# A change to a kernel

A Trainium2 kernel in raw Bass for eight cores. Each change is traced through the code before it is run; then its result is given, and at the end why.

## The inputs

From the reference program:

~~~python
D_MODEL = 1024
BATCH = 8
SEQ = 4096
DEPTH = 2
D_MIX = D_MODEL
D_A = D_MIX // 2
D_B = D_MIX - D_A
CHUNK = 128
H_A = 4
HD_A = D_A // H_A
H_B = 4
HD_B = D_B // H_B
CONV_W = 31
D_FF = 4 * D_MODEL
IN_COLS = 2 * D_A + 2 * D_B
EPS = 1e-6
def setup_inputs(seed: int = 0) -> dict:
    key = jax.random.key(seed)
    ks = jax.random.split(key, 20)
    f32 = jnp.float32
    nrm = lambda k, shape, scale: jax.random.normal(k, shape, f32) * scale
    return {
        "x": jax.random.normal(ks[0], (BATCH, SEQ, D_MODEL), f32),
        "norm1_g": 1.0 + nrm(ks[1], (DEPTH, D_MODEL), 0.05),
        "w_in": nrm(ks[2], (DEPTH, D_MODEL, IN_COLS), D_MODEL ** -0.5),
        "sgu_ln_g": 1.0 + nrm(ks[3], (DEPTH, D_A), 0.05),
        "sgu_ln_b": nrm(ks[4], (DEPTH, D_A), 0.02),
        "sgu_w": nrm(ks[5], (DEPTH, H_A, CHUNK, CHUNK), CHUNK ** -0.5),
        "sgu_b": 1.0 + nrm(ks[6], (DEPTH, H_A, CHUNK), 0.1),
        "conv_w": nrm(ks[7], (DEPTH, CONV_W, D_B), CONV_W ** -0.5),
        "conv_b": nrm(ks[8], (DEPTH, D_B), 0.02),
        "conv_ln_g": 1.0 + nrm(ks[9], (DEPTH, D_B), 0.05),
        "conv_ln_b": nrm(ks[10], (DEPTH, D_B), 0.02),
        "w_out": nrm(ks[11], (DEPTH, D_MIX, D_MODEL), D_MIX ** -0.5),
        "norm2_g": 1.0 + nrm(ks[12], (DEPTH, D_MODEL), 0.05),
        "w_ff1": nrm(ks[13], (DEPTH, D_MODEL, D_FF), D_MODEL ** -0.5),
        "w_ff2": nrm(ks[14], (DEPTH, D_FF, D_MODEL), D_FF ** -0.5),
        "final_g": 1.0 + nrm(ks[15], (D_MODEL,), 0.05),
    }
~~~

## The kernel

This version passes the check below. Parts that the changes do not touch are left out, as marked.

~~~python
import numpy as np
from contextlib import ExitStack
import concourse.bass as bass
import concourse.mybir as mybir
from concourse.bass_utils import run_bass_kernel_spmd
F32 = mybir.dt.float32
BF16 = mybir.dt.bfloat16
AF = mybir.ActivationFunctionType
ALU = mybir.AluOpType
AX = mybir.AxisListType
D = 1024
T = 4096
TB = 1024
NB = T // TB
DFF = 4096
EPS = 1e-6
NSLOT = 8
KW = 31
PH = 4
NM = TB // PH
NQ = (KW - 1 + PH - 1) // PH + 1
HALO = NQ - 1
NS = NQ * PH
O_G1, O_G2, O_GF, O_SLG, O_SLB, O_CB, O_CG, O_CBE = 0, 16, 32, 40, 48, 56, 88, 120
NPV = 152
T_WS, T_BIAS, T_TAP = 0, 1024, 2048
NPT = 2048 + 32 * NS
LI = 2
SLOTS = 8
FILLS = [("wi", 2), ("wi", 3), ("wi", 1), ("wi", 0)] + [("tap", g) for g in range(4)] + [("wo", 0), ("wo", 1)]
SEVEN = FILLS[:]
# ... lines 32 to 35 left out
KEPT_NO = {f: k for k, f in enumerate(FILLS)}
V_BANK = (0, 1, 3, 1, 0, 1, 4, 5)
MEAN_BANK = (2, 0, 3, 3)
VAR_BANK = (2, 6)
U_BANK = ((2, 3), (3, 7), (7, 6), (0, 1))
SGU_BANK = ((1, 5), (4, 2), (5, 3), (2, 5))
OUT_BANK = (4, 0, 7, 6, 2, 1, 3)
def seven(i, q):
    return i >= LI and q in (1, 2)
def fills_of(i):
    return SEVEN if i >= LI else FILLS
ALL_FILLS = [(i, f) for i in range(LI * NB) for f in fills_of(i)]
PLACE = {key: n for n, key in enumerate(ALL_FILLS)}
def slot_of(i, *fill):
    return PLACE[(i, fill)] % SLOTS
def done_with(i, fill):
    kind = fill[0]
    if kind == "wi":
        return {2: ("proj", i, 1, 3), 3: ("proj", i, 1, 3), 1: ("v", i, 7), 0: ("u", i, 3, 1)}[fill[1]]
    if kind == "tap":
        return ("conv", i, fill[1])
    if kind == "wo":
        return ("wout", i, 1, 4 * fill[1] + 3)
    if kind in ("w1", "s"):
        return ("product", "p3", i, fill[1], 3) if seven(i, fill[1]) else ("ff1", i, fill[1], 1, 4 * fill[2] + 3)
    return ("ff2", i, fill[1], 1, 4 * fill[2] + 3)
def fill_before(i, *fill):
    n = PLACE[(i, fill)] - SLOTS
    return ALL_FILLS[n] if n >= 0 else None
def slot_before(i, *fill):
    prior = fill_before(i, *fill)
    return done_with(*prior) if prior else None
def following(na, nb):
    out = [[] for _ in range(na)]
    ia = ib = 0
    while ia < na or ib < nb:
        if ib >= nb or (ia < na and ia * nb <= ib * na):
            ia += 1
        else:
            out[ia - 1].append(ib)
            ib += 1
    return out
class Counts:
    def __init__(self, nc, stack, known):
        self.nc, self.stack, self.known = nc, stack, known
        self.handle, self.value, self.now = {}, {}, {}
    def sem(self, kind):
        if kind not in self.handle:
            self.handle[kind] = self.stack.enter_context(self.nc.semaphore("s_" + kind))
        return self.handle[kind]
    def tick(self, kind, *key, by=1):
        self.value[kind] = self.value.get(kind, 0) + by
        self.now[(kind,) + key] = self.value[kind]
        return self.sem(kind), by
    def dma(self, kind, *key):
        return self.tick(kind, *key, by=16)
class Waits:
    def __init__(self, engine, counts):
        self.engine, self.counts, self.seen = engine, counts, {}
    def wait_ge(self, kind, *key):
        v = self.counts.known.get((kind,) + key)
        if v is None:
            assert not self.counts.known, (kind,) + key
            return
        if self.seen.get(kind, 0) < v:
            self.engine.wait_ge(self.counts.sem(kind), v)
            self.seen[kind] = v
def build_once(known):
    nc = bass.Bass("TRN2", target_bir_lowering=False)
    xT = nc.dram_tensor("xT", [D, T], F32, kind="ExternalInput").ap()
    w_in = nc.dram_tensor("w_in", [2 * D, 2048], F32, kind="ExternalInput").ap()
    w_out = nc.dram_tensor("w_out", [2 * D, D], F32, kind="ExternalInput").ap()
    w_ff1 = nc.dram_tensor("w_ff1", [2 * D, DFF], F32, kind="ExternalInput").ap()
    w_ff2 = nc.dram_tensor("w_ff2", [2 * DFF, D], F32, kind="ExternalInput").ap()
    pv_d = nc.dram_tensor("pv", [128, NPV], F32, kind="ExternalInput").ap()
    pt_d = nc.dram_tensor("pt", [128, NPT], F32, kind="ExternalInput").ap()
    outT = nc.dram_tensor("outT", [D, T], F32, kind="ExternalOutput").ap()
    tapd = nc.dram_tensor("tapd", [8, 128, 4096], BF16, kind="Internal").ap()
    spd = nc.dram_tensor("spd", [4, PH, 128, NM], BF16, kind="Internal").ap()
    gad = nc.dram_tensor("gad", [4, PH, 128, NM], BF16, kind="Internal").ap()
    wbd = nc.dram_tensor("wbd", [LI, len(FILLS), 128, 4096], BF16, kind="Internal").ap()
    ssd = nc.dram_tensor("ssd", [LI, 4, 2, 128, 4096], BF16, kind="Internal").ap()
    st = ExitStack()
    C = Counts(nc, st, known)
    def sb(name, shape, dt):
        return st.enter_context(nc.sbuf_tensor(name, shape, dt))
    X = sb("X", [128, 8, TB], F32)
    H = sb("H", [128, 8, TB], BF16)
    MIX = sb("MIX", [128, 8, TB], BF16)
    U = sb("U", [128, 4, TB], BF16)
    VN = sb("VN", [128, 8, 512], BF16)
    Fb = sb("F", [128, 2, 8, 512], BF16)
    GP = sb("GP", [128, 4, PH, HALO + NM], BF16)
    TAIL = sb("TAIL", [128, 2, 4, PH, HALO], BF16)
    SIG = sb("SIG", [128, 2, 512], F32)
    RT = sb("RT", [128, 2, 512], F32)
    SQ = sb("SQ", [128, 2, 1024], BF16)
    CS = sb("CS", [128, 2, NM], BF16)
    NSD = sb("NSD", [128, 2, 512], F32)
    W = sb("W", [128, SLOTS, 8, 512], BF16)
    TP8 = sb("TP8", [128, 32, 128], BF16)
    NSF = sb("NSF", [128, 512], F32)
    PV = sb("PV", [128, NPV], F32)
    TAPS = sb("TAPS", [128, 32, NS], BF16)
    MASK = sb("MASK", [128, 32], BF16)
    WM = sb("WM", [128, 8, 128], BF16)
    ADD = sb("ADD", [128, 8, 128], F32)
    ONESB = sb("ONESB", [128, 128], BF16)
    SEL = sb("SEL", [128, 128], BF16)
    ONESJ = sb("ONESJ", [128, 128], BF16)
    NEGJ = sb("NEGJ", [128, 128], BF16)
    CBS = sb("CBS", [128, 8], F32)
    CBC = sb("CBC", [128, 32], F32)
    ST = sb("ST", [128, 8, 6], F32)
    MV = sb("MV", [128, 8, 2], F32)
    SDV = sb("SDV", [128, 8], F32)
    RV = sb("RV", [128, 8], F32)
    EPSC = sb("EPSC", [128, 1], F32)
    WARM = sb("WARM", [128, 1], F32)
    PSA = st.enter_context(nc.psum_tensor("ps", [128, 4096], F32))
    def bank(b, n=1):
        return PSA[:, b * 512:(b + n) * 512]
# ... lines 158 to 162 left out
    PT = F_f32[:, 0:NPT]
    NJF = F_f32[:, NPT:NPT + 128]
    def gv(tc):
        return F_f32[:, tc * 512:(tc + 1) * 512]
    def cc_buf(gi):
        return (MIX_f32[:, 0:1024], MIX_f32[:, 1024:2048], SIGf, NSDf)[gi]
    def tsl(tt):
        return slice(tt * 512, (tt + 1) * 512)
    def chunks(ap):
        return ap.rearrange("p (c j m) -> p c j m", c=4, j=PH)
    def phases(ap):
        return ap.rearrange("p j (c m) -> p c j m", c=4)
    def mixv(kc, tt):
        return MIX[:, kc, :].rearrange("p (j m) -> p j m", j=PH)[:, :, tt * 128:(tt + 1) * 128]
    def pvc(off, i):
        return PV[:, off + i: off + i + 1]
    def xs(dc, tt):
        return X[:, dc, tsl(tt)]
    def ms(dc, tt):
        return MIX_f32[:, dc * 512:(dc + 1) * 512]
    def sqbuf(name, dc):
        return X2[:, dc, :] if name == "u" else VN[:, dc, :]
    def sqfirst(name):
        flat = (U if name == "u" else VN)[:].rearrange("p a b -> p (a b)")
        return flat[:, 0:1024].bitcast(F32)
    SQ_F32 = SQ[:].rearrange("p a b -> p (a b)").bitcast(F32)
    def sqpart(name, dc):
        return sqfirst(name) if dc == 0 else SQ_F32[:, (dc % 2) * 512:(dc % 2) * 512 + 512]
    def half(slot, k):
        return W[:, slot, 4 * k:4 * k + 4, :].rearrange("p a b -> p (a b)")
    VNf = VN[:].rearrange("p a b -> p (a b)")
    GPf = GP[:].rearrange("p a b c -> p (a b c)")
    def product(name):
        return (VNf[:, 0:2048], VNf[:, 2048:4096], GPf[:, 0:2048], GPf[:, 2048:4096])[name - 1]
    def part(name, j):
        return {"p1": SQ_F32[:, (j % 2) * 512:(j % 2) * 512 + 512], "u2": SIG[:, j % 2, :], "u3": RT[:, j % 2, :],
                "rc": NSD[:, j % 2, :]}[name]
    def f_event(i, q, tt, hc):
        return ("fa" if seven(i, q) and (tt or hc >= 4) else "f", i, q, tt, hc)
    def added(i, n, tt):
        return tt == 1 if n == "n2" else n == "nf" or i % LI > 0
    NADD = 4
    def tapflat(slot):
        return W[:, slot, :, :].rearrange("p a b -> p (a b)")
    def mean_ap(gi):
        return RT[:, gi // 2, (gi % 2) * NM:(gi % 2 + 1) * NM]
    relu_slots = [SIG[:, 0, :], SIG[:, 1, :], RT[:, 0, :], RT[:, 1, :]]
    NL = LI * NB
    def place(i):
        return i // LI, i % LI
    def is_last(i):
        return i % LI == LI - 1
    def has_more(i):
        return is_last(i) and i + 1 < NL
    def carry_of(i):
        if i == 0:
            return []
        if i % LI:
            return [("ss1", 1), ("h1", 8)]
        return [("fs", 1), ("fx", 10), ("xr", 8)]
    def expand(parts):
        return [(n, k) for n, c in parts for k in range(c)]
    def tensor_program():
        pe, on = nc.tensor, Waits(nc.tensor, C)
        emptied = {}
        turn = {"banks": [0, 1, 2, 3, 4, 5], "k": 0}
        def set_banks(banks):
            turn["banks"], turn["k"] = banks, 0
        def next_bank():
            b = turn["banks"][turn["k"] % len(turn["banks"])]
            turn["k"] += 1
            return b
        def claim(b, *by):
            if b in emptied:
                on.wait_ge(*emptied[b])
            emptied[b] = by
        def weights_in(i, *fill):
            if i == 0 and fill[0] == "wi" and fill[1] >= 2:
                return
            if fill[0] == "tap":
                if i >= LI:
                    on.wait_ge("tapld%d" % fill[1], i)
                return
            on.wait_ge("w%d" % slot_of(i, *fill), i, fill)
        def norm_sum(i, n, tt, buf):
            b = 6 + tt
            claim(b, "ln", i, n, tt)
            first = NADD if added(i, n, tt) else 0
            for dc in range(first, 8):
                if dc == first and first:
                    on.wait_ge("sqadd", i, n, tt, NADD)
                else:
                    on.wait_ge("sq", i, n, tt, dc)
                mm = pe.matmul(bank(b), lhsT=ONESB[:], rhs=sqbuf(buf, dc), start=(dc == first), stop=(dc == 7))
            mm.then_inc(*C.tick("ss", i, n, tt))
        def gated(i, tt, gi):
            sv, sg = slot_of(i, "wi", 2), slot_of(i, "wi", 3)
            weights_in(i, "wi", 2)
            weights_in(i, "wi", 3)
# ... lines 262 to 274 left out
        def gated_first(tt):
            sv, sg = slot_of(0, "wi", 2), slot_of(0, "wi", 3)
            for gi in range(3):
                proj_banks[(0, tt, gi)] = (2 * gi, 2 * gi + 1)
# ... lines 279 to 289 left out
        def v_mm(i, tc):
            s = slot_of(i, "wi", 1)
            weights_in(i, "wi", 1)
            b = V_BANK[tc]
            claim(b, "gv", i, tc)
            for dc in range(8):
                on.wait_ge("h", i, "n1", tc // 4, dc)
                mm = pe.matmul(bank(b), lhsT=H[:, dc, tc * 128:(tc + 1) * 128], rhs=W[:, s, dc, :],
                               start=(dc == 0), stop=(dc == 7))
            mm.then_inc(*C.tick("v", i, tc))
        def u_mm(i, cc, tt):
            s = slot_of(i, "wi", 0)
            weights_in(i, "wi", 0)
            b = U_BANK[cc][tt]
            claim(b, "ug", i, cc, tt)
            for dc in range(8):
                mm = pe.matmul(bank(b), lhsT=W[:, s, dc, cc * 128:(cc + 1) * 128], rhs=H[:, dc, tsl(tt)],
                               start=(dc == 0), stop=(dc == 7))
            mm.then_inc(*C.tick("u", i, cc, tt))
        def conv_mm(i, gi):
            l = i % LI
            tapf = tapflat(slot_of(i, "tap", gi))
            weights_in(i, "tap", gi)
            on.wait_ge("spread%d" % gi, i)
            on.wait_ge("halo", i)
            b0 = 4 + 2 * (gi % 2)
            for a in range(PH):
# ... lines 317 to 319 left out
                if i < LI:
                    on.wait_ge("taps", i, gi, a)
                    on.wait_ge("tap8", i, gi)
                o = bank(b)[:, (a % 2) * NM:(a % 2 + 1) * NM]
# ... lines 324 to 328 left out
        def conv_mean(i, gi):
            b = MEAN_BANK[gi]
            claim(b, "cmean", i, gi)
            on.wait_ge("csum", i, gi)
            pe.matmul(bank(b)[:, 0:NM], lhsT=NEGJ[:], rhs=CS[:, gi % 2, :], start=True,
                      stop=True).then_inc(*C.tick("mean", i, gi))
        def conv_var(i, pair):
            b = VAR_BANK[pair]
            claim(b, "cln", i, pair)
            for k in range(2):
                on.wait_ge("csq", i, 2 * pair + k)
                for a in range(PH):
                    mm = pe.matmul(bank(b)[:, k * NM:(k + 1) * NM], lhsT=ONESJ[:],
                                   rhs=SQ[:, k, a * NM:(a + 1) * NM], start=(a == 0), stop=(a == PH - 1))
            mm.then_inc(*C.tick("var", i, pair))
        def sgu_mm(i, h, cg):
            l = i % LI
            b = SGU_BANK[h][cg]
            claim(b, "sgu1", i, h, cg)
            for k in range(4):
                tc = cg * 4 + k
                on.wait_ge("vn", i, tc)
                mm = pe.matmul(bank(b)[:, k * 128:(k + 1) * 128], lhsT=VN[:, tc, h * 128:(h + 1) * 128],
                               rhs=WM[:, l * 4 + h, :], start=True, stop=True)
            mm.then_inc(*C.tick("sgu", i, h, cg))
        def wout_mm(i, tt, dco, b, kcs):
            s = slot_of(i, "wo", dco // 4)
            weights_in(i, "wo", dco // 4)
            for kc in kcs:
# ... lines 358 to 366 left out
        def wout_whole(i, tt, dco):
            b = next_bank()
            claim(b, "xo", i, tt, dco)
            wout_mm(i, tt, dco, b, range(8))
        def ff1_mm(i, q, tt, hc):
            s = slot_of(i, "w1", q, hc // 4)
            weights_in(i, "w1", q, hc // 4)
            b = next_bank()
            claim(b, "f", i, q, tt, hc)
            ff1_bank[(i, q, tt, hc)] = b
            for dc in range(8):
                on.wait_ge("h", i, "n2", tt, dc)
                mm = pe.matmul(bank(b), lhsT=W[:, s, dc, (hc % 4) * 128:(hc % 4 + 1) * 128], rhs=H[:, dc, tsl(tt)],
                               start=(dc == 0), stop=(dc == 7))
            mm.then_inc(*C.tick("ff1", i, q, tt, hc))
        def seven_quarter(i, q):
            w = [slot_of(i, "w1", q, 0), slot_of(i, "w1", q, 1), slot_of(i, "s", q, 0), slot_of(i, "s", q, 1)]
            banks = [next_bank() for _ in range(6)]
            seven_bank[(i, q)] = banks
            def of(slot, k, j):
                return [W[:, slot, 4 * k + kc, j * 128:(j + 1) * 128] for kc in range(4)]
            def tile(k, tt):
                return [H[:, 4 * k + kc, tsl(tt)] for kc in range(4)]
            def summed(name):
                return [product(name)[:, kc * 512:(kc + 1) * 512] for kc in range(4)]
            def multiply(kind, j, b, lhs, rhs, start):
                for kc in range(4):
                    mm = pe.matmul(bank(b), lhsT=lhs[kc], rhs=rhs[kc], start=start and kc == 0,
                                   stop=kc == 3, skip_group_check=True)
                mm.then_inc(*C.tick("product", kind, i, q, j))
            def p1(j):
                claim(banks[3 * (j % 2)], "f", i, q, 0, j)
                multiply("p1", j, banks[3 * (j % 2)], of(w[0], 0, j), tile(0, 0), True)
            def p6(j):
                claim(banks[3 * (j % 2) + 1], "combined", "c21", i, q, j)
                multiply("p6", j, banks[3 * (j % 2) + 1], of(w[2], 1, j), summed(2), True)
            def p5(j):
                claim(banks[3 * (j % 2) + 2], "combined", "c12", i, q, j)
                multiply("p5", j, banks[3 * (j % 2) + 2], of(w[2], 0, j), summed(1), True)
            def p2(j):
                on.wait_ge("p1c", i, q, j)
                multiply("p2", j, banks[3 * (j % 2)], of(w[0], 1, j), tile(1, 0), False)
            def p7(j):
                on.wait_ge("combined", "u2", i, q, j)
                multiply("p7", j, banks[3 * (j % 2) + 1], of(w[3], 0, j), summed(3), False)
            def p4(j):
                on.wait_ge("combined", "u3", i, q, j)
                multiply("p4", j, banks[3 * (j % 2) + 1], of(w[1], 1, j), summed(4), False)
            def p3(j):
                on.wait_ge("combined", "c22", i, q, j)
                multiply("p3", j, banks[3 * (j % 2) + 2], of(w[3], 1, j), tile(1, 1), False)
# ... lines 418 to 445 left out
        def ff2_part(i, q, tt, dco, b, hcs, first, final):
            s = slot_of(i, "w2", q, dco // 4)
            weights_in(i, "w2", q, dco // 4)
            for hc in hcs:
                on.wait_ge(*f_event(i, q, tt, hc))
                mm = pe.matmul(bank(b), lhsT=W[:, s, hc, (dco % 4) * 128:(dco % 4 + 1) * 128], rhs=Fb[:, tt, hc, :],
                               start=first and hc == hcs[0], stop=final and hc == hcs[-1])
            if final:
                mm.then_inc(*C.tick("ff2", i, q, tt, dco))
                ff2_bank[(i, q, tt, dco)] = b
        def ff2_mm(i, q, tt, dco):
            b = next_bank()
            claim(b, "xf", i, q, tt, dco)
            ff2_part(i, q, tt, dco, b, (0, 1, 2, 4, 5, 6, 3, 7) if seven(i, q) else range(8), True, True)
# ... lines 460 to 569 left out
    def side_of(i):
        if not is_last(i):
            return expand([("none", 1), ("ss0", 1), ("h0", 8)])
        return expand([("none", 1), ("fs", 1), ("fx", 10)] + ([("sq1", 8), ("ss1", 1)] if has_more(i) else []))
    def scalar_program():
        act, on = nc.scalar, Waits(nc.scalar, C)
# ... lines 576 to 616 left out
        def rstd(i, n, tt, ns, free=None):
            on.wait_ge("eps")
            on.wait_ge("ss", i, n, tt)
            if free is not None:
                on.wait_ge(*free)
            if prev["seven"]:
                on.wait_ge("f", *prev["seven"], 0, 3)
            act.activation(out=ns, in_=bank(6 + tt), func=AF.Ln, bias=EPSC[:], scale=1.0 / D).then_inc(*C.tick("ln", i, n, tt))
            on.wait_ge("ln", i, n, tt)
            act.activation(out=ns, in_=ns, func=AF.Exp, scale=-0.5).then_inc(*C.tick("rstd", i, n, tt))
        def rstd1(i, tt):
            rstd(i, "n1", tt, NSD[:, tt, :], ("h", i - 1, "n2", tt, 7) if i else None)
        def rstdf(i, tt):
            free = ("fin", i, 0, 7) if tt else (("fin", i - LI, 1, 7) if i >= LI else None)
            rstd(i, "nf", tt, NSF[:], free)
        def warm(func):
            act.activation(out=WARM[:], in_=EPSC[:], func=func)
        def tanh(i, tt, gi):
            on.wait_ge("proj", i, tt, gi)
            if tt == 0 and gi < 2 and i > 0:
                on.wait_ge("f", i - 1, 3, 1, 7)
            elif tt or gi >= 2:
                on.wait_ge("glu", i, *((tt, gi - 2) if gi >= 2 else (0, gi + 2)))
            act.activation(out=SIG[:, gi % 2, :], in_=bank(proj_banks.get((i, tt, gi), (0, 0))[1]), func=AF.Sigmoid
                           ).then_inc(*C.tick("tanh", i, tt, gi))
        def v_gelu(i, tc):
            on.wait_ge("v", i, tc)
            if i == 0:
                on.wait_ge("add")
                on.wait_ge("wm")
                on.wait_ge("tapcast")
            elif tc == 0:
                on.wait_ge("ff2", i - 1, 3, 1, 7)
            act.activation(out=gv(tc), in_=bank(V_BANK[tc]), func=AF.Gelu).then_inc(*C.tick("gv", i, tc))
        def u_gelu(i, cc, tt):
            on.wait_ge("u", i, cc, tt)
            if cc == 0:
                on.wait_ge("ss", i, "n1", 1)
            act.activation(out=U[:, cc, tsl(tt)], in_=bank(U_BANK[cc][tt]),
                           func=AF.Gelu).then_inc(*C.tick("ug", i, cc, tt))
        def conv_mean(i, gi):
            on.wait_ge("mean", i, gi)
            if i > 0 and gi == 0:
                on.wait_ge("f", i - 1, 3, 1, 7)
            act.activation(out=mean_ap(gi), in_=bank(MEAN_BANK[gi])[:, 0:NM],
                           func=AF.Identity).then_inc(*C.tick("cmean", i, gi))
        def conv_sq(i, gi):
            on.wait_ge("evac", i, gi)
            if gi >= 2:
                on.wait_ge("var", i, 0)
            elif i > 0:
                on.wait_ge("sgu2", i - 1, 3, 1)
            act.activation(out=SQ[:, gi % 2, :], in_=cc_buf(gi), func=AF.Square).then_inc(*C.tick("csq", i, gi))
        def ln_conv(i, p):
            on.wait_ge("eps")
            on.wait_ge("var", i, p)
            on.wait_ge("evac", i, 2 * p + 1)
            act.activation(out=RT[:, p, :], in_=bank(VAR_BANK[p]), func=AF.Ln, bias=EPSC[:],
                           scale=1.0 / 128.0).then_inc(*C.tick("cln", i, p))
            on.wait_ge("cln", i, p)
            act.activation(out=RT[:, p, :], in_=RT[:, p, :], func=AF.Exp, scale=-0.5).then_inc(*C.tick("crstd", i, p))
        def ln_v(i, p):
            ts = slice(4 * p, 4 * p + 4)
            on.wait_ge("vstat", i, 4 * p + 3)
            act.activation(out=SDV[:, ts], in_=MV[:, ts, 1], func=AF.Ln, bias=EPSC[:],
                           scale=1.0).then_inc(*C.tick("vln", i, p))
            on.wait_ge("vln", i, p)
            if i > 0:
                on.wait_ge("vn", i - 1, 4 * p + 3)
            act.activation(out=RV[:, ts], in_=SDV[:, ts], func=AF.Exp, scale=-0.5).then_inc(*C.tick("vrstd", i, p))
        def silu(i, gi):
            l = i % LI
            on.wait_ge("cnorm", i, gi)
            on.wait_ge("tail", i, gi)
            cc = cc_buf(gi)
            for a in range(PH):
                k = (l * 4 + gi) * 4 + a
                s = act.activation(out=GP[:, gi, a, HALO:HALO + NM], in_=cc[:, a * NM:(a + 1) * NM], func=AF.Silu,
                                   bias=pvc(O_CBE, k), scale=pvc(O_CG, k))
            s.then_inc(*C.tick("silu", i, gi))
# ... lines 697 to 711 left out
        def relu_square(i, q, name, j, tt, hc):
            v = part(name, j)
            act.activation(out=v, in_=v, func=AF.Relu).then_inc(*C.tick("relua", i, q, tt, hc))
            on.wait_ge("relua", i, q, tt, hc)
            on.wait_ge("ff2", i, q - 1, tt, 7)
            act.activation(out=Fb[:, tt, hc, :], in_=v, func=AF.Square).then_inc(*C.tick("fa", i, q, tt, hc))
# ... lines 718 to 748 left out
        def n2_rstd(i, tt):
            rstd(i, "n2", tt, NSD[:, tt, :], ("silu", i, 3))
# ... lines 751 to 852 left out
    def vector_program():
        dve, on = nc.vector, Waits(nc.vector, C)
# ... lines 855 to 867 left out
        def sq_add(i, n, tt, k, buf):
            if not added(i, n, tt):
                return
            on.wait_ge("sq", i, n, tt, k)
            if k > 1:
                on.wait_ge("sqadd", i, n, tt, k - 1)
            out = sqbuf(buf, NADD) if k == NADD else sqfirst(buf)
            dve.tensor_tensor(out=out, in0=sqfirst(buf), in1=sqpart(buf, k),
                              op=ALU.add).then_inc(*C.tick("sqadd", i, n, tt, k))
        def final_x(i, tt, dc):
            on.wait_ge("rstd", i, "nf", tt)
            on.wait_ge("sq", i, "nf", tt, dc)
            on.wait_ge("xf", i, 3, tt, dc)
            dve.scalar_tensor_tensor(out=xs(dc, tt), in0=xs(dc, tt), scalar=pvc(O_GF, dc), in1=NSF[:], op0=ALU.mult,
                                     op1=ALU.mult).then_inc(*C.tick("fin", i, tt, dc))
        def final_step(i, tt, k):
            if k % 5 < 4:
                final_x(i, tt, (k // 5) * 4 + k % 5)
        def gate(i, tt, gi):
            on.wait_ge("tanh", i, tt, gi)
            if i and not is_last(i):
                on.wait_ge("h", i, "n1", 1, 7)
            if i and is_last(i):
                on.wait_ge("wout", i - 1, 1, 7)
            dve.tensor_tensor(out=phases(mixv(4 + gi, tt)), in0=chunks(SIG[:, gi % 2, :]),
                              in1=chunks(bank(proj_banks.get((i, tt, gi), (0, 0))[0])), op=ALU.mult).then_inc(*C.tick("glu", i, tt, gi))
        def taps(i, k):
            l, gi, a = i % LI, k // 5, k % 5 - 1
            if a < 0:
# ... lines 897 to 903 left out
                return
            before = slot_before(i, "tap", gi)
            if before is not None:
                on.wait_ge(*before)
                on.wait_ge("ws%d" % slot_of(i, "tap", gi), *fill_before(i, "tap", gi))
            lg = l * 4 + gi
            out = tapflat(slot_of(i, "tap", gi))[:, a * 1024:(a + 1) * 1024].rearrange("p (q c s) -> p q c s", c=32, s=PH)
            dve.tensor_tensor(out=out, in0=TAPS[:, lg * 4 + a, 0:32].rearrange("p (q s) -> p q s", s=PH).unsqueeze(2)
                              .to_broadcast([128, 8, 32, PH]),
                              in1=MASK[:].unsqueeze(1).unsqueeze(3).to_broadcast([128, 8, 32, PH]),
                              op=ALU.mult).then_inc(*C.tick("taps", i, gi, a))
        def cast_taps():
            on.wait_ge("pv", 0)
            on.wait_ge("jones")
            on.wait_ge("ptap", 0)
            dve.tensor_scalar(out=NJF, in0=ONESJ[:], scalar1=-1.0 / 128, scalar2=None,
                              op0=ALU.mult).then_inc(*C.tick("njf"))
            dve.tensor_copy(out=TAPS[:].rearrange("p a s -> p (a s)"),
                            in_=PT[:, T_TAP:T_TAP + 32 * NS]).then_inc(*C.tick("tapcast"))
            dve.tensor_reduce(out=CBS[:], in_=PV[:, O_CB:O_CB + 32].rearrange("p (g a) -> p g a", a=PH), op=ALU.add,
                              axis=AX.X).then_inc(*C.tick("cbs"))
# ... lines 925 to 937 left out
        def conv_red(i, gi):
            l, b0 = i % LI, 4 + 2 * (gi % 2)
            on.wait_ge("conv", i, gi)
            if gi >= 2:
                on.wait_ge("mean", i, gi - 2)
            elif i > 0:
                on.wait_ge("mean", i - 1, gi + 2)
            dve.tensor_reduce(out=CS[:, gi % 2, :], in_=bank(b0, 2).rearrange("p (a m) -> p m a", a=PH), op=ALU.add,
                              axis=AX.X).then_inc(*C.tick("csum", i, gi))
            dve.tensor_copy(out=TAIL[:, l, gi], in_=GP[:, gi, :, NM:NM + HALO]).then_inc(*C.tick("tail", i, gi))
# ... lines 948 to 967 left out
        def conv_norm(i, gi):
            on.wait_ge("crstd", i, gi // 2)
            on.wait_ge("csq", i, gi)
            c3 = cc_buf(gi).rearrange("p (a m) -> p a m", a=PH)
            rs = mean_ap(gi).unsqueeze(1).to_broadcast([128, PH, NM])
            dve.tensor_tensor(out=c3, in0=c3, in1=rs, op=ALU.mult).then_inc(*C.tick("cnorm", i, gi))
        def v_stat(i, tc):
            on.wait_ge("gv", i, tc)
            if i > 0:
                on.wait_ge("vln", i - 1, tc // 4)
            dve.bn_stats(out=ST[:, tc, :], in_=gv(tc)).then_inc(*C.tick("vst", i, tc))
            on.wait_ge("vst", i, tc)
            dve.bn_aggr(out=MV[:, tc, :], in_=ST[:, tc, :]).then_inc(*C.tick("vstat", i, tc))
# ... lines 981 to 1014 left out
        def wout_add(i, tt, dco):
            on.wait_ge("wout", i, tt, dco)
            if i % LI == 0:
                on.wait_ge("x%d%d" % (tt, dco), i)
            else:
                on.wait_ge("sq", i, "n1", tt, dco)
            dve.tensor_tensor(out=chunks(xs(dco, tt)), in1=chunks(xs(dco, tt)),
                              in0=bank(wout_bank.get((i, tt, dco), 0)).rearrange("p (j c m) -> p c j m", j=PH, c=4),
                              op=ALU.add).then_inc(*C.tick("xo", i, tt, dco))
        def ff1_mul(i, q, tt, hc):
            on.wait_ge("relu", i, q, tt, hc)
            if q:
                on.wait_ge("ff2", i, q - 1, tt, 7)
            else:
                on.wait_ge("vn", i, 7)
            dve.tensor_tensor(out=Fb[:, tt, hc, :], in0=bank(ff1_bank.get((i, q, tt, hc), 0)),
                              in1=relu_slots[(q * 16 + tt * 8 + hc) % 4], op=ALU.mult).then_inc(*C.tick("f", i, q, tt, hc))
        def weight_sum(i, q, k):
            s0, s1 = slot_of(i, "w1", q, 0), slot_of(i, "w1", q, 1)
            on.wait_ge("w%d" % s0, i, ("w1", q, 0))
            on.wait_ge("w%d" % s1, i, ("w1", q, 1))
# ... lines 1036 to 1058 left out
            def quarter(k, tt):
                return H[:, 4 * k:4 * k + 4, tsl(tt)]
            def v(name):
                return product(name).rearrange("p (a b) -> p a b", a=4)
# ... lines 1063 to 1065 left out
        def seven_add(kind, i, q, j, b, add, out):
            dve.tensor_tensor(out=out, in0=bank(seven_bank.get((i, q), [0] * 6)[3 * (j % 2) + b]), in1=add,
                              op=ALU.add).then_inc(*C.tick("combined", kind, i, q, j))
# ... lines 1069 to 1104 left out
        def ff2_add(i, q, tt, dco):
            on.wait_ge("ff2", i, q, tt, dco)
            if q == 0:
                on.wait_ge("sq", i, "n2", tt, dco)
                on.wait_ge("h", i, "n2", tt, dco)
            else:
                on.wait_ge("xf", i, q - 1, tt, dco)
            dve.tensor_tensor(out=xs(dco, tt), in0=bank(ff2_bank.get((i, q, tt, dco), 0)), in1=xs(dco, tt),
                              op=ALU.add).then_inc(*C.tick("xf", i, q, tt, dco))
# ... lines 1114 to 1121 left out
        for k in range(10):
            taps(0, k)
        for i in range(NL):
            nb, l = place(i)
            more, last = has_more(i), is_last(i)
            on.wait_ge("tailzero")
            for gi in range(4):
                if i > 0:
                    on.wait_ge("conv", i - 1, gi)
                    on.wait_ge("gout%d" % gi, i - 1)
                if i >= LI:
                    on.wait_ge("tail", i - LI, gi)
            if i > LI:
                on.wait_ge("product", "p3", i - 1, 2, 3)
            elif i > 0:
                on.wait_ge("st1", i - 1, 2)
            dve.tensor_copy(out=GP[:, :, :, 0:HALO], in_=TAIL[:, l]).then_inc(*C.tick("halo", i))
            carry = expand(carry_of(i))
            fol = following(4, len(carry))
            for gi in range(4):
                gate(i, 0, gi)
                if i == 0 and gi == 3:
                    for dc in range(8):
                        norm_h(0, "n1", 1, dc, xs)
                for k in fol[gi]:
                    what, dc = carry[k]
                    if what == "h1":
                        norm_h(i, "n1", 1, dc, xs)
                    elif what == "fx":
                        final_step(i - 1, 1, dc)
            if nb == 0 and i:
                for k in range(5):
                    taps(i, k)
            extra = (list(range(5, 15)) if i else list(range(10, 15))) if nb == 0 else []
            fol = following(11, len(extra))
            stage = [0, -1, 1, -1, -1, 2, -1, -1, 3, -1, -1]
            for k in range(11):
                if stage[k] >= 0:
                    gate(i, 1, stage[k])
                for j in fol[k]:
                    taps(i, extra[j])
            if i == 0:
                late_consts()
            conv_red(i, 0)
            v_stat(i, 0)
            conv_evac(i, 0)
            if nb == 0:
                for k in range(15, 17):
                    taps(i, k)
            v_stat(i, 1)
            conv_red(i, 1)
            conv_evac(i, 1)
            if nb == 0:
                for k in range(17, 20):
                    taps(i, k)
            v_stat(i, 2)
            conv_red(i, 2)
            v_stat(i, 3)
            conv_evac(i, 2)
            conv_norm(i, 0)
            conv_norm(i, 1)
            conv_red(i, 3)
            for tc in range(4):
                v_norm(i, tc)
            conv_evac(i, 3)
            for tc in range(4, 8):
                v_stat(i, tc)
            sgu(i, 0, 0)
            sgu(i, 1, 0)
            conv_norm(i, 2)
            conv_norm(i, 3)
            sgu(i, 2, 0)
            sgu(i, 3, 0)
            for tc in range(4, 8):
                v_norm(i, tc)
            for h in range(4):
                sgu(i, h, 1)
            for dco in range(8):
                wout_add(i, 0, dco)
                if 2 <= dco <= NADD + 1:
                    sq_add(i, "n2", 0, dco - 1, "v")
            for dco in range(8):
                wout_add(i, 1, dco)
                if 2 <= dco <= NADD + 1:
                    sq_add(i, "n2", 1, dco - 1, "u")
                if 2 <= dco <= 5:
                    norm_h(i, "n2", 0, 2 * dco - 4, xs)
                    norm_h(i, "n2", 0, 2 * dco - 3, xs)
            for q in range(3):
                fol = following(8, 9)
                if seven(i, q):
                    seven_sums(i, q)
                for hc in range(0 if seven(i, q) else 8):
                    ff1_mul(i, q, 0, hc)
                    if q == 0:
                        for k in fol[hc]:
                            if k:
                                norm_h(i, "n2", 1, k - 1, xs)
                for hc in range(0 if seven(i, q) else 8):
                    ff1_mul(i, q, 1, hc)
                    if q in (1, 2) and hc % 2:
                        weight_sum(i, q, hc // 2 + 1)
                for k in range(16):
                    if q == 0 and seven(i, 1) and k in (2, 5, 8, 11):
                        tile_sum(i, k // 3 + 1)
                    ff2_add(i, q, k // 8, k % 8)
                    if more and q == 2 and 2 <= k <= 2 * NADD and k % 2 == 0:
                        sq_add(i + 1, "n1", 0, k // 2, "u")
            for hc in range(8):
                ff1_mul(i, 3, 0, hc)
            for dco in range(8):
                ff2_add(i, 3, 0, dco)
                if more:
                    norm_h(i + 1, "n1", 0, dco, ms)
                if 2 <= dco <= NADD + 1:
                    if last:
                        sq_add(i, "nf", 0, dco - 1, "v")
                    else:
                        sq_add(i + 1, "n1", 0, dco - 1, "u")
            side = side_of(i)
            fol = following(8, len(side))
            for hc in range(8):
                ff1_mul(i, 3, 1, hc)
                for j in fol[hc]:
                    what, k = side[j]
                    if what == "fx":
                        final_step(i, 0, k)
                    elif what == "h0":
                        norm_h(i + 1, "n1", 0, k, xs)
                    elif what == "sq1" and 1 <= k <= NADD:
                        sq_add(i + 1, "n1", 1, k, "u")
            for dco in range(8):
                ff2_add(i, 3, 1, dco)
                if more:
                    norm_h(i + 1, "n1", 1, dco, ms)
                if 2 <= dco <= NADD + 1:
                    if last:
                        sq_add(i, "nf", 1, dco - 1, "v")
                    else:
                        sq_add(i + 1, "n1", 1, dco - 1, "u")
        for k in range(10):
            final_step(NL - 1, 1, k)
    def pool_program():
        gp, on = nc.gpsimd, Waits(nc.gpsimd, C)
        src_of = {
            "wi": lambda l, f: w_in[l * D:(l + 1) * D, f[1] * 512:(f[1] + 1) * 512],
            "wo": lambda l, f: w_out[l * D:(l + 1) * D, f[1] * 512:(f[1] + 1) * 512],
            "w1": lambda l, f: w_ff1[l * D:(l + 1) * D, f[1] * 1024 + f[2] * 512:f[1] * 1024 + f[2] * 512 + 512],
            "w2": lambda l, f: w_ff2[l * DFF + f[1] * 1024:l * DFF + (f[1] + 1) * 1024, f[2] * 512:(f[2] + 1) * 512],
        }
        def masks():
            gp.memset(MASK[:], 1.0).then_inc(*C.tick("mz", 0))
            on.wait_ge("mz", 0)
            gp.affine_select(out=MASK[:], in_=MASK[:], pattern=[[-PH, 32]], compare_op=ALU.is_ge, fill=0.0, base=0,
                             channel_multiplier=1).then_inc(*C.tick("mz", 1))
            on.wait_ge("mz", 1)
            gp.affine_select(out=MASK[:], in_=MASK[:], pattern=[[PH, 32]], compare_op=ALU.is_ge, fill=0.0, base=PH - 1,
                             channel_multiplier=-1).then_inc(*C.tick("mask"))
            gp.memset(TAIL[:], 0.0).then_inc(*C.tick("tailzero"))
        def consts():
            on.wait_ge("pt", 0)
            on.wait_ge("mask")
            on.wait_ge("tailzero")
            for j in range(PH):
                rows = slice(32 * j, 32 * j + 32)
                if j:
                    on.wait_ge("wmq", j - 1)
                w = gp.affine_select(out=WM[rows].rearrange("p a (j m) -> p a j m", j=PH),
                                     in_=PT[rows, T_WS:T_WS + 1024].rearrange("p (a j m) -> p a j m", a=8, j=PH),
                                     pattern=[[0, 8], [1, PH], [PH, 32]], compare_op=ALU.is_ge, fill=0.0, base=-j,
                                     channel_multiplier=-PH)
                w.then_inc(*(C.tick("wmq", j) if j < PH - 1 else C.tick("wm")))
        gp.memset(SEL[:], 0.0).then_inc(*C.tick("sz"))
        on.wait_ge("sz")
        gp.affine_select(out=SEL[:].rearrange("p (c j) -> p c j", j=PH), in_=SEL[:].rearrange("p (c j) -> p c j", j=PH),
                         pattern=[[0, 32], [1, PH]], compare_op=ALU.not_equal, fill=1.0, base=0,
                         channel_multiplier=-1).then_inc(*C.tick("sel"))
        for i in range(NL):
            l = i % LI
            for fill in fills_of(i):
                if fill[0] == "tap":
                    continue
                s = slot_of(i, *fill)
                if i == 0 and fill == ("wi", 2):
                    masks()
                    on.wait_ge("x06", 0)
                    for kc in range(8):
                        gp.dma_start(out=W[:, s:s + 2, kc, :],
                                     in_=w_in[kc * 128:(kc + 1) * 128, 1024:2048].rearrange("p (a c) -> p a c", a=2)).then_inc(*C.dma("wk%d" % kc, 0))
                    on.wait_ge("x17", 0)
                if i == 0 and fill[0] == "wi" and fill[1] >= 2:
                    continue
                before = slot_before(i, *fill)
                if before is not None:
                    on.wait_ge(*before)
                if fill == ("wo", 0):
                    on.wait_ge("spread3", i)
                elif fill == ("w1", 0, 1):
                    on.wait_ge("gather3", i)
                prior = fill_before(i, *fill)
                if prior and prior[0] < LI and prior[1][0] != "tap":
                    on.wait_ge("ws%d" % s, *prior)
                    if prior[1][0] == "w1" and prior[1][1] in (1, 2):
                        on.wait_ge("sums", prior[0], prior[1][1], 4)
                if fill[0] == "s":
                    on.wait_ge("st%d" % fill[2], l, fill[1])
                    gp.dma_start(out=tapflat(s), in_=ssd[l, fill[1], fill[2]]).then_inc(*C.dma("w%d" % s, i, fill))
                    continue
                if i >= LI:
                    on.wait_ge("ws%d" % slot_of(l, *fill), l, fill)
                    gp.dma_start(out=tapflat(s), in_=wbd[l, KEPT_NO[fill]]).then_inc(*C.dma("w%d" % s, i, fill))
                    continue
                src = src_of[fill[0]](l, fill).rearrange("(kc p) c -> p kc c", p=128)
                gp.dma_start(out=W[:, s, :, :], in_=src).then_inc(*C.dma("w%d" % s, i, fill))
                if i == 0 and fill == ("wi", 0):
                    consts()
    def sync_program():
        sp, on = nc.sync, Waits(nc.sync, C)
        def x_load(i, tt, dc):
            nb = i // LI
            if i > 0:
                on.wait_ge("out%d%d" % (tt, dc // 4), i - 1)
            t0 = nb * TB + tt * 512
            sp.dma_start(out=xs(dc, tt), in_=xT[dc * 128:(dc + 1) * 128, t0:t0 + 512]).then_inc(*C.dma("x%d%d" % (tt, dc), i))
        def x_ahead(i, tt, dc):
            nb = i // LI
            t0 = nb * TB + tt * 512
            if tt == 0:
                on.wait_ge("wout", i - 1, 1, 7)
            else:
                on.wait_ge("h", i, "n1", 0, dc)
            sp.dma_start(out=ms(dc, tt), in_=xT[dc * 128:(dc + 1) * 128, t0:t0 + 512]).then_inc(*C.dma("xm%d" % dc, i, tt))
        def spread_out(i, gi):
            on.wait_ge("glu", i, 1, gi)
            sp.dma_start(out=spd[gi].rearrange("a (c j) m -> (a c) (j m)", j=PH),
                         in_=MIX[:, 4 + gi, :]).then_inc(*C.dma("sout%d" % gi, i))
        def spread_in(i, gi):
            on.wait_ge("sout%d" % gi, i)
            if i > 0:
                on.wait_ge("gout%d" % gi, i - 1)
                on.wait_ge("conv", i - 1, gi)
                if i <= LI:
                    on.wait_ge("st1", i - 1, 2)
                else:
                    on.wait_ge("product", "p3", i - 1, 2, 3)
            sp.dma_start(out=GP[:, gi, :, HALO:HALO + NM],
                         in_=spd[gi].rearrange("a p m -> p a m")).then_inc(*C.dma("spread%d" % gi, i))
        def gather_out(i, gi):
            on.wait_ge("silu", i, gi)
            sp.dma_start(out=gad[gi].rearrange("a p m -> p a m"),
                         in_=GP[:, gi, :, HALO:HALO + NM]).then_inc(*C.dma("gout%d" % gi, i))
        def gather_in(i, gi):
            on.wait_ge("gout%d" % gi, i)
            sp.dma_start(out=MIX[:, 4 + gi, :],
                         in_=gad[gi].rearrange("a (c j) m -> (a c) (j m)", j=PH)).then_inc(*C.dma("gather%d" % gi, i))
        def keep(i, *fill):
            s = slot_of(i, *fill)
            if i == 0 and fill[0] == "wi" and fill[1] >= 2:
                for kc in range(8):
                    on.wait_ge("wk%d" % kc, 0)
            else:
                on.wait_ge("w%d" % s, i, fill)
            sp.dma_start(out=wbd[i, KEPT_NO[fill]], in_=tapflat(s)).then_inc(*C.dma("ws%d" % s, i, fill))
        def keep_sums(i, q):
            on.wait_ge("sums", i, q, 2)
            sp.dma_start(out=ssd[i, q, 0], in_=VNf[:, 0:4096]).then_inc(*C.dma("st0", i, q))
            on.wait_ge("sums", i, q, 4)
            sp.dma_start(out=ssd[i, q, 1], in_=GPf[:, 0:4096]).then_inc(*C.dma("st1", i, q))
        def out_store(i, tt, hf):
            nb = i // LI
            c0 = nb * TB + tt * 512
            on.wait_ge("fin", i, tt, hf * 4 + 3)
            dst = outT.rearrange("(dc p) t -> p dc t", p=128)[:, hf * 4:hf * 4 + 4, c0:c0 + 512]
            sp.dma_start(out=dst, in_=X[:, hf * 4:hf * 4 + 4, tsl(tt)]).then_inc(*C.dma("out%d%d" % (tt, hf), i))
        sp.dma_start(out=PV[:], in_=pv_d).then_inc(*C.dma("pv", 0))
        for dc in range(8):
            x_load(0, 0, dc)
        sp.dma_start(out=PT[:, T_TAP:], in_=pt_d[:, T_TAP:]).then_inc(*C.dma("ptap", 0))
        on.wait_ge("wk2", 0)
        for dc in range(8):
            x_load(0, 1, dc)
        sp.dma_start(out=PT[:, 0:T_TAP], in_=pt_d[:, 0:T_TAP]).then_inc(*C.dma("pt", 0))
        for i in range(NL):
            more = has_more(i)
            if i >= LI:
                for gi in range(4):
                    on.wait_ge(*slot_before(i, "tap", gi))
                    on.wait_ge("tapst%d" % gi, i % LI)
                    s = slot_of(i, "tap", gi)
                    sp.dma_start(out=tapflat(s), in_=tapd[(i % LI) * 4 + gi]).then_inc(*C.dma("tapld%d" % gi, i))
            if i >= LI and i % LI == 0:
                for hf in range(2):
                    out_store(i - 1, 1, hf)
                for dc in range(8):
                    x_load(i, 0, dc)
            for gi in range(4):
                spread_out(i, gi)
                if gi:
                    spread_in(i, gi - 1)
            spread_in(i, 3)
            for gi in range(4):
                if i < LI:
                    on.wait_ge("taps", i, gi, PH - 1)
                    sp.dma_start(out=tapd[(i % LI) * 4 + gi],
                                 in_=tapflat(slot_of(i, "tap", gi))).then_inc(*C.dma("tapst%d" % gi, i))
            if i >= LI and i % LI == 0:
                for dc in range(8):
                    x_load(i, 1, dc)
            if i < LI:
                for cg in (2, 3, 1, 0):
                    keep(i, "wi", cg)
            gather_out(i, 0)
            gather_out(i, 1)
            gather_in(i, 0)
            gather_in(i, 1)
            gather_out(i, 2)
            gather_out(i, 3)
            gather_in(i, 2)
            gather_in(i, 3)
            if i < LI:
                keep(i, "wo", 0)
                keep(i, "wo", 1)
                for q in range(4):
                    for k in range(2):
                        keep(i, "w1", q, k)
                    for k in range(2):
                        keep(i, "w2", q, k)
                    if q in (1, 2):
                        keep_sums(i, q)
                    if q == 0 and more:
                        for dc in range(8):
                            x_ahead(i + 1, 0, dc)
            if more:
                if i >= LI:
                    for dc in range(8):
                        x_ahead(i + 1, 0, dc)
                for dc in range(8):
                    x_ahead(i + 1, 1, dc)
            if is_last(i):
                for hf in range(2):
                    out_store(i, 0, hf)
        for hf in range(2):
            out_store(NL - 1, 1, hf)
        for tt in range(2):
            for hf in range(2):
                on.wait_ge("out%d%d" % (tt, hf), NL - 1)
    proj_banks, wout_bank, ff1_bank, ff2_bank, seven_bank = {}, {}, {}, {}, {}
    with nc.allow_low_precision(reason="sums of four f32 values, rounded once to the matmul's bf16"):
        tensor_program()
        scalar_program()
        vector_program()
        pool_program()
        sync_program()
    st.close()
    return nc, C.now
def build_program():
    _, counts = build_once({})
    nc, _ = build_once(counts)
    return nc
def prep_shared(inp):
    f = lambda a: np.ascontiguousarray(np.asarray(a, dtype=np.float32))
    pv = np.zeros((128, NPV), np.float32)
    pv[:, O_G1:O_G1 + 16] = f(inp["norm1_g"]).reshape(2, 8, 128).transpose(2, 0, 1).reshape(128, 16)
    pv[:, O_G2:O_G2 + 16] = f(inp["norm2_g"]).reshape(2, 8, 128).transpose(2, 0, 1).reshape(128, 16)
    pv[:, O_GF:O_GF + 8] = f(inp["final_g"]).reshape(8, 128).T
    pv[:, O_SLG:O_SLG + 8] = f(inp["sgu_ln_g"]).reshape(8, 128).T
    pv[:, O_SLB:O_SLB + 8] = f(inp["sgu_ln_b"]).reshape(8, 128).T
    def phase(a):
        return np.repeat(f(a).reshape(32, 32).T, PH, axis=0)
    pv[:, O_CB:O_CB + 32] = phase(inp["conv_b"])
    pv[:, O_CG:O_CG + 32] = phase(inp["conv_ln_g"])
    pv[:, O_CBE:O_CBE + 32] = phase(inp["conv_ln_b"])
    pt = np.zeros((128, NPT), np.float32)
    order = np.arange(128).reshape(32, PH).T.reshape(128)
    pt[:, T_WS:T_WS + 1024] = f(inp["sgu_w"])[:, :, order][:, :, :, order].transpose(3, 0, 1, 2).reshape(128, 1024)
    pt[:, T_BIAS:T_BIAS + 1024] = np.broadcast_to(f(inp["sgu_b"])[:, :, order].reshape(1, 1024), (128, 1024))
    cw = f(inp["conv_w"]).reshape(2, KW, 16, 32)
    tp = np.zeros((32, PH, 2, 16, NS), np.float32)
    for j in range(PH):
        tp[:, j, :, :, j:j + KW] = cw[:, ::-1].transpose(3, 0, 2, 1)
    pt[:, T_TAP:] = tp.reshape(128, 32 * NS)
    return {
        "w_in": f(inp["w_in"]).reshape(2 * D, 2048),
        "w_out": f(inp["w_out"]).reshape(2 * D, D),
        "w_ff1": f(inp["w_ff1"]).reshape(2 * D, DFF),
        "w_ff2": f(inp["w_ff2"]).reshape(2 * DFF, D),
        "pv": pv,
        "pt": pt,
    }
_CACHE = {}
def kernel(**inputs):
    x = np.asarray(inputs["x"], dtype=np.float32)
    B = x.shape[0]
    shared = prep_shared(inputs)
    if "prog" not in _CACHE:
        _CACHE["prog"] = build_program()
    nc = _CACHE["prog"]
    in_maps = []
    for b in range(B):
        m = dict(shared)
        m["xT"] = np.ascontiguousarray(x[b].reshape(T // 128, 32, PH, D).transpose(3, 0, 2, 1).reshape(D, T))
        in_maps.append(m)
    res = run_bass_kernel_spmd(nc, in_maps, core_ids=list(range(B)))
    out = np.empty((B, T, D), np.float32)
    for b in range(B):
        o = np.asarray(res.results[b]["outT"]).reshape(D, T // 128, PH, 32)
        out[b] = o.transpose(1, 3, 2, 0).reshape(T, D)
    return out
~~~

## The check

Each version is built for the chip and then run in the instruction-level simulator with its race detector on. The run must end, and the outputs must be finite and agree with the reference within bounds. A version can fail by a data race, a semaphore race, a deadlock, NaN or inf, wrong values, a read of memory that it has not written, or a refusal by the build. The simulator fills memory that was never written with NaN and refuses most reads of bytes that still belong to an earlier tile.

## Change 1, to the kernel above

~~~diff
--- before.py
+++ after.py
@@ -1382,6 +1382,10 @@
             else:
                 on.wait_ge("w%d" % s, i, fill)
             sp.dma_start(out=wbd[i, KEPT_NO[fill]], in_=tapflat(s)).then_inc(*C.dma("ws%d" % s, i, fill))
+        def keep_taps(i, gi):
+            on.wait_ge("taps", i, gi, PH - 1)
+            sp.dma_start(out=tapd[(i % LI) * 4 + gi],
+                         in_=tapflat(slot_of(i, "tap", gi))).then_inc(*C.dma("tapst%d" % gi, i))
         def keep_sums(i, q):
             on.wait_ge("sums", i, q, 2)
             sp.dma_start(out=ssd[i, q, 0], in_=VNf[:, 0:4096]).then_inc(*C.dma("st0", i, q))
@@ -1419,11 +1423,6 @@
                 if gi:
                     spread_in(i, gi - 1)
             spread_in(i, 3)
-            for gi in range(4):
-                if i < LI:
-                    on.wait_ge("taps", i, gi, PH - 1)
-                    sp.dma_start(out=tapd[(i % LI) * 4 + gi],
-                                 in_=tapflat(slot_of(i, "tap", gi))).then_inc(*C.dma("tapst%d" % gi, i))
             if i >= LI and i % LI == 0:
                 for dc in range(8):
                     x_load(i, 1, dc)
@@ -1439,6 +1438,8 @@
             gather_in(i, 2)
             gather_in(i, 3)
             if i < LI:
+                for gi in range(0, 4):
+                    keep_taps(i, gi)
                 keep(i, "wo", 0)
                 keep(i, "wo", 1)
                 for q in range(4):
~~~

### Trace

1. Hunks in order.
   - Hunk 1 adds `keep_taps(i, gi)`: a wait on `taps` (i, gi, 3), then a DMA from the tap slot in `W` to `tapd[(i % LI) * 4 + gi]`, incrementing `tapst%d` by 16.
   - Hunk 2 removes the same wait and DMA from between `spread_in(i, 3)` and the `keep(i, "wi", cg)` stores.
   - Hunk 3 calls `keep_taps` for gi 0 to 3 after `gather_in(i, 3)` and before `keep(i, "wo", 0)`, under `i < LI`.

2. Is the store itself unchanged? Source, destination, semaphore and wait are identical, with the same `i < LI` guard, so four stores occur for i=0 and four for i=1. `range(0, 4)` covers all four groups. Shapes are 128 by 4096 bf16 on both sides. Nothing new is asked of the operands.

3. Can the move hang the sync queue? The wait `on.wait_ge("taps", i, gi, PH - 1)` now follows `gather_out(i, 3)`, which waits `silu` (i, 3). silu follows `cnorm`, and through it the convolution, whose `on.wait_ge("taps", i, gi, a)` already required those ticks. The moved wait is therefore met on arrival. Removing it earlier only lets the wi keeps and gathers issue sooner. No cycle forms.

4. Do readers of `tapd` still find data? For i >= LI the code does `on.wait_ge("tapst%d" % gi, i % LI)` before loading. For i=2 this is the value of block 0 and for i=3 that of block 1, and both stores were issued earlier on the same program. Each semaphore increases 16, then 32, with block 1's store a whole block later. This closes.

5. Who next writes the tap slots? For i=0 the places are wi 0..3, taps 4..7, `wo` 8 and 9 in slots 0 and 1. Later fills take places 10, 11, 12..., so places 12..15 go to slots 4..7, over taps 0..3. The exact names at those places sit in the left-out lines 32 to 35; the argument needs only that they are ordinary gpsimd fills, and `src_of` gives only w1 and w2 there.

6. What does gpsimd wait on before the fill at place 12? `before` is `done_with(0, ("tap", 0))`, that is `("conv", 0, 0)`. The other candidate is `if prior and prior[0] < LI and prior[1][0] != "tap":`, which skips the `ws` wait precisely when the previous holder is a tap. No printed line in `pool_program` waits on `tapst`; the only printed wait on it is sync's at i >= LI. So `conv` protects the matmul's reading of the slot, and nothing named protects the store's reading.

7. What closed this before? The pool queue waits `on.wait_ge("gather3", i)` at fill ("w1", 0, 1), and the stores were issued ahead of that gather on the same sync queue. The Trainium skill's DMA page says that a DMA semaphore increment is a strongly ordered write, landing only after every earlier write of that SDMA engine. It also says that the engine count follows the slowest dims. Both the stores and the gather have 128 there, so k is 16 for each. A complete gather3 therefore implied complete tap stores.

8. Does that still hold? Now `gather_in(i, 3)` is issued first and the stores after it. gather3 reaching its count says nothing about later DMAs. Could the conv wait cover them? No: conv (0, gi) precedes silu (0, 3), which precedes the stores' issue. Could `ws` waits at places 8 to 11 cover them? Those refer to the wi keeps, issued before the gathers. The `wo` keeps come after the stores, but are waited on only when slots 0 and 1 are refilled, at place 16 or later, after slots 4..7 have been written.

9. Timing, block 0: sync issues gather3, then four 1 MiB stores from slots 4..7. gpsimd, on gather3's completion, issues its fills into slots 4..7 with conv already met. The store reads and fill writes can overlap, and no semaphore links them. The overwritten bytes would also be saved to `tapd` and loaded at i=2.

10. Block 1: assuming 26 fills per block (10 plus 16 w1/w2), taps sit at places 30..33, in slots 6, 7, 0, 1. The fills eight places later again see a tap as prior and wait only on conv. The same hole recurs. Vector's writes of block 1 taps wait on `ws` of the intervening fill, so they add nothing new.

11. Weighing: no hang, no shape fault and no unwritten read was found. The one fault is the unordered pair of tap-slot store and following weight fill, present on every schedule as a missing edge. Wrong tap values at block 2 would be its later consequence. The forecast is a data race on `W`.

Verdict before the run: it fails with a data race (chance of passing: 6 in 100).

### Result

The version failed with a data race.

~~~text
RaceCondition: Single-core race (core 0)
WRITE(W) without proper synchronization with prior op READ(W) that updates s_tapst0 to 16, but this WRITE only waited on s_tapst0 >= 0. Both are SDMA packets (numbered per (queue, engine) ring, over the whole run, in the order their producers registered them): prior is packets on HWDGE queue of SP (qSPDynamicHW) engines 0,1,2,3,4,5,6,7,8,9,10,11,12,13,14,15 (#39 on engine 0); current is packets on SWDGE queue 0 (qPoolDynamic) engines 0,1,2,3,4,5,6,7,8,9,10,11,12,13,14,15 (#14 on engine 0): different DMA queues, and nothing but a waited semaphore orders packets across queues. Remedy: wait the e [cut]
Prior Instruction I-25156 :  SP DMACopy out=[dt.bfloat16@tapd_set:[[4096, 128], [1, 4096]]] in=[dt.bfloat16@W_set+16384:[[32768, 128], [1, 4096]]] queue=qSPDynamicHW mode=Copy oob_is_err=True cce_op=AluOpType.bypass single_packet=False ant_dge_precooked=True  update:S[s_tapst0]+=16
Current Instruction I-24686 :  PL DMACopy out=[dt.bfloat16@W_set+16384:[[32768, 128], [512, 8], [1, 512]]] in=[dt.float32@w_ff2_set:[[1024, 128], [131072, 8], [1, 512]]] queue=qPoolDynamic mode=Copy oob_is_err=True cce_op=AluOpType.bypass single_packet=False ant_dge_precooked=False  update:S[s_w4]+=16
~~~

## Trying a fix

Steps 6 to 9 found this: prior I-25156 stores `W_set+16384`, slot 4, and adds 16 to `s_tapst0`; current I-24686 writes `w_ff2` there having waited for 0. The message's remedy is cut. The patch makes the Pool wait for every tap store's own count, in both storing blocks.

~~~diff
--- before.py
+++ after.py
@@ -1320,4 +1320,6 @@
                     on.wait_ge("gather3", i)
                 prior = fill_before(i, *fill)
+                if prior and prior[0] < LI and prior[1][0] == "tap":
+                    on.wait_ge("tapst%d" % prior[1][1], prior[0])
                 if prior and prior[0] < LI and prior[1][0] != "tap":
                     on.wait_ge("ws%d" % s, *prior)
~~~

Each refill of a stored tap slot now waits for that store's full 16 or 32, covering all four groups and blocks 0 and 1. In neither block do the stores need the fills held for them, so no cycle is expected. Block 1's increment follows the Pool's wait for 16 through later fills, their saves and the tap writes. Left-out fill names carry a small risk; an unrelated ordering lost by the move is the main one. Chance of passing: 92 in 100.

The patched version passed the check.

The pass confirms the missing edge: the refills of all four tap slots, in blocks 0 and 1, now wait for the store's own count. The patch cures the fault and keeps the moved stores. Each such refill, and the Pool fills queued behind it, are held until the tap store has finished. Issuing the stores between `gather_out(i, 3)` and `gather_in(i, 3)` would let the wait on `gather3` cover them again, but it would take back part of the move; it was not tried. The patched version was not run on a chip.

## Why change 1 failed

The deciding rule is from the Trainium skill's DMA page: the same engines do not order DMAs of different queues, and a completion semaphore that is waited for does. Before the change, the Pool's `on.wait_ge("gather3", i)` at ("w1", 0, 1) protected the stores, because they were issued ahead of that gather on the same queue and both use all 16 engines. On a chip, `tapd` could receive `w_ff2` bytes, to be loaded as taps in block 2; this was not run.

The trace in hindsight. The forecast was right, by the real cause, and steps 6 to 8 decided it. Recounted: the SP order gives 19 loads, 8 spreads, 4 keeps and 8 gathers before the first tap store, which matches #39 counted from 0. Step 5 left the fill's name open because of lines 32 to 35; the message supplies `w_ff2`. Step 10 rested on an assumed 26 fills per block, and its block 1 race was not shown by a run of its own. The added wait in the patched version takes `prior[0]` 0 and 1, so it covers that block as well.

To carry over. When a DMA that reads a reused buffer is moved later on its queue, look for the next writer, be it an engine or a DMA on another queue, and check that something it waits for still comes after the moved DMA's read. That can be the moved DMA's own semaphore, or the semaphore of a DMA that is still issued after it and runs on all of the same rings.
